# A change to a kernel

A Trainium2 kernel in raw Bass. Each change is traced through the code before it is run; then its result is given, and at the end why.

## The inputs

From the reference program:

~~~python
D_MODEL = 1024
BATCH = 1
SEQ = 256
DEPTH = 1
MLA_HEADS = 8
QK_NOPE_DIM = 64
QK_ROPE_DIM = 32
QK_HEAD_DIM = QK_NOPE_DIM + QK_ROPE_DIM
V_HEAD_DIM = 64
Q_LORA_RANK = 256
KV_LORA_RANK = 128
ROPE_THETA = 10000.0
Q_BLOCK = 128
MLA_OUT = MLA_HEADS * V_HEAD_DIM
MLA_IN = Q_LORA_RANK + KV_LORA_RANK + QK_ROPE_DIM
RWKV_HEADS = 8
RWKV_HEAD_DIM = 64
RWKV_DIM = RWKV_HEADS * RWKV_HEAD_DIM
DECAY_LORA = 64
ICLR_LORA = 64
VRES_LORA = 32
GATE_LORA = 128
RWKV_GN_EPS = 64e-5
RWKV_IN = 3 * RWKV_DIM + DECAY_LORA + ICLR_LORA + GATE_LORA
N_IN = MLA_IN + RWKV_IN
MIX_DIM = MLA_OUT + RWKV_DIM
N_EXPERTS = 32
TOP_K = 4
D_FF_EXPERT = D_MODEL
SWIGLU_LIMIT = 7.0
SWIGLU_ALPHA = 1.702
EXPERT_BLOCK = 128
DEEPNORM_ALPHA = (2 * DEPTH) ** 0.25
DEEPNORM_BETA = (8 * DEPTH) ** -0.25
LN_EPS = 1e-5
RMS_EPS = 1e-6
DEPTH_2 = 2
D_MIX = D_MODEL
HEAD_DIM = 64
FOX_WIDTH = D_MIX // 4
DIL_WIDTH = D_MIX // 4
HGRN_WIDTH = D_MIX // 2
FOX_HEADS = FOX_WIDTH // HEAD_DIM
HGRN_EXPAND = 128
def setup_inputs(seed=0):
    out = dict(first_inputs(seed))
    for name, value in second_inputs(seed + 1).items():
        if name != "x":
            out[name + "_2"] = value
    return out
def setup_inputs(seed=0):
    import zlib
    import numpy as np
    out = dict(_drawn_inputs(seed))
    spreads = {}
    factors = {'q_norm_g': 3.226,
     'kv_norm_g': 3.079,
     'mla_out_g': 2.913,
     'rwkv_w2': 4.918,
     'rwkv_a2': 3.145,
     'rwkv_k_k': 5.948,
     'rwkv_k_a': 5.257,
     'rwkv_gn_g': 4.098,
     'rwkv_gn_b': 4.517,
     'router_b': 3.451,
     'exp_b1': 7.83,
     'exp_b2': 5.177,
     'ffn1_norm_2': 4.718,
     'mix_norm_2': 4.033,
     'hgrn_lower_bounds_2': 32.443,
     'hgrn_out_norm_2': 24.764,
     'ffn2_norm_2': 5.658,
     'final_norm_2': 8.212}
    for name, (base, spread) in spreads.items():
        noise = np.random.default_rng([zlib.crc32(name.encode()), seed]).standard_normal(out[name].shape)
        drawn = base * np.exp(spread * noise) if base else spread * noise
        out[name] = jnp.asarray(drawn.astype(out[name].dtype))
    for name, factor in factors.items():
        out[name] = (out[name] * factor).astype(out[name].dtype)
    return out
~~~

## The kernel

This version passes the check below. Parts that the changes do not touch are left out, as marked.

~~~python
from contextlib import ExitStack
import numpy as np
import concourse.bass as bass
from concourse import mybir
ALU = mybir.AluOpType
ACT = mybir.ActivationFunctionType
F32 = mybir.dt.float32
F32R = mybir.dt.float32r
I32 = mybir.dt.int32
U8 = mybir.dt.uint8
AX_X = mybir.AxisListType.X
P = 128
# ... lines 13 to 15 left out
DC = D // P
# ... lines 17 to 32 left out
LAYERS = 2
# ... lines 34 to 37 left out
RING2 = 4
# ... lines 39 to 42 left out
FFN_UNITS, MIX_UNITS, WOUT_UNITS = 33, 14, 4
LAYER_UNITS = 2 * FFN_UNITS + MIX_UNITS + WOUT_UNITS
# ... lines 45 to 118 left out
    at, where = 0, {}
# ... lines 120 to 130 left out
ROWS_B = [("ln1_b", 8), ("c", 8), ("ln2_g", 8), ("ln2_b", 8), ("ffn1_norm_2", 16), ("mix_norm_2", 16),
          ("hgrn_lower_bounds_2", 8), ("hgrn_out_norm_2", 8), ("ffn2_norm_2", 16), ("final_norm_2", 8)]
def row_places(rows, base):
    at, out = base, {}
# ... lines 135 to 144 left out
        self.engine, self.sem, self.own, self.count = engine, sem, own, {}
# ... lines 146 to 152 left out
class Stage:
# ... lines 154 to 161 left out
    def sem(self, name):
        return self.pool[self.names.setdefault(name, len(self.names))]
    def __exit__(self, *e):
        self.block.__exit__(*e)
        if e[0] is None and self.names:
            first = self.pool[0].num
            assert [s.num for s in self.pool] == list(range(first, first + len(self.pool)))
            self.nc.all_engine_barrier(sems_to_clear=range(first, first + len(self.names)))
        return False
def build(nc, A, out, stop=None):
    with ExitStack() as ctx:
# ... lines 173 to 189 left out
        loaded2 = [ctx.enter_context(nc.semaphore(f"slot_loaded_2_{i}")) for i in range(RING2)]
# ... lines 191 to 271 left out
        with ExitStack() as c1, Stage(nc, pool) as S:
# ... lines 273 to 296 left out
            def tile_high(act, n):
                if n == 0:
                    act.wait_ge(sem("kv_loaded"), 16)
                elif n == 1:
# ... lines 301 to 332 left out
            def _(act):
# ... lines 334 to 349 left out
                for n in range(N_TILES):
# ... lines 351 to 368 left out
                    elif n == 6:
# ... lines 370 to 372 left out
                    elif n == 8:
                        act.wait_ge(sem("angles_ready"), 1)
                        st.tell(nc.scalar.activation(tab[turn_rows, 2:4, :], tab[turn_rows, 2:4, :], ACT.Sin), "tables")
                    elif n == 11:
# ... lines 377 to 380 left out
            def _(dve):
# ... lines 382 to 418 left out
                for n in range(N_TILES):
# ... lines 420 to 433 left out
                    elif n == 5:
                        rope_bounds(dve, st, *(tab[turn_rows, j, :] for j in range(4)))
                    elif n == 7:
                        dve.wait_ge(sem("latent_roots"), 1)
                        st.tell(nc.vector.reciprocal(roots[:, 0, :], roots[:, 0, :]), "latent_factors")
                    elif n == 8:
                        st.step(nc.vector.reciprocal(roots[:, 1, :], roots[:, 1, :]), "latent_factors")
                    elif n == 9:
# ... lines 442 to 444 left out
                    elif n == 10:
                        dve.wait_ge(sem("tables"), 1)
# ... lines 447 to 449 left out
                    elif n == 12:
# ... lines 451 to 852 left out
        with ExitStack() as c5, Stage(nc, pool) as S:
# ... lines 854 to 891 left out
            def _(pe):
# ... lines 893 to 1050 left out
                for c in range(NCH):
# ... lines 1052 to 1055 left out
                    if ph:
                        ins.then_inc(sem("u_ready"), 1)
# ... lines 1058 to 1134 left out
            def _(dve):
# ... lines 1136 to 1204 left out
                for a in range(TT):
                    dve.wait_ge(sem("u_ready"), a + 1)
# ... lines 1207 to 1279 left out
        def layer_norm(S, x, root, sq, banks, total=None):
# ... lines 1281 to 1320 left out
        with ExitStack() as c7, Stage(nc, pool) as S:
# ... lines 1322 to 1429 left out
            def _(dve):
# ... lines 1431 to 1436 left out
                for m in range(DC):
# ... lines 1438 to 1443 left out
                    elif m == DC - 1:
                        st.tell(nc.vector.tensor_tensor(total[:, :], total[:, :], xT[:, m, :], ALU.add), "x_added")
                    elif m:
# ... lines 1447 to 1491 left out
        with ExitStack() as c8:
# ... lines 1493 to 1502 left out
            with nc.Fori(0, n_passes) as p, Stage(nc, pool) as S:
# ... lines 1504 to 1535 left out
                def _(pe):
# ... lines 1537 to 1578 left out
                    def turn_units(e):
                        pe.wait_ge(sem("u_ready"), e + 1)
# ... lines 1581 to 1615 left out
                    def body(i, first=False):
                        up(i * 2 - 1, 1, i - 1)
                        if not first:
# ... lines 1619 to 1622 left out
                        if not first:
# ... lines 1624 to 1633 left out
                    body(1, first=True)
# ... lines 1635 to 1686 left out
                def _(dve):
# ... lines 1688 to 1702 left out
                    def units(e):
# ... lines 1704 to 1712 left out
                        nc.vector.tensor_tensor(lin[:, :], lin[:, :], sg[:, :], ALU.mult).then_inc(sem("u_ready"), 1)
# ... lines 1714 to 1725 left out
                    def body(i, first=False):
                        pick_rows(i)
                        up_done(i * 2 - 1)
                        if not first:
# ... lines 1730 to 1745 left out
                    body(1, first=True)
# ... lines 1747 to 1758 left out
        AHEAD = 2
        FOX_ROWS = 36
        ring2 = sb("ring2", [P, RING2, SLOT])
        w_bufs = [[t[:, k, :] for k in range(AHEAD + 1)] for t in (sb(f"w_{part}", [P, AHEAD + 1, SLOT], F32R) for part in ("high", "low"))]
# ... lines 1763 to 1767 left out
        fox_bias = sb("fox_bias", [FOX_ROWS, LAYERS])
        level_masks = sb("level_masks", [P, NLEV, P], U8)
        U_MIX = FFN_UNITS
        U_OUT = U_MIX + MIX_UNITS
        U_FFN2 = U_OUT + WOUT_UNITS
        U_ALL = LAYERS * LAYER_UNITS
# ... lines 1774 to 1776 left out
        BUFS = AHEAD + 1
# ... lines 1778 to 1781 left out
        def load2(sp, u):
            L, n = divmod(u, LAYER_UNITS)
            if u >= RING2:
                sp.wait_ge(low2, u - RING2 + 1)
            dst = ring2[:, u % RING2, :]
            if n < FFN_UNITS or n >= U_FFN2:
                which = "ffn1" if n < FFN_UNITS else "ffn2"
                mat, g = ffn_unit(n if n < FFN_UNITS else n - U_FFN2)
                w = A[f"{which}_w_{mat}_2"]
                if mat == "down":
                    dst = dst.rearrange("p (x n) -> p x n", x=2)
                    src = w[L, T * g:T * g + T, :].rearrange("(x p) n -> p x n", p=P)
                else:
                    dst = dst.rearrange("p (c n) -> p c n", c=DC)
                    src = w[L, :, T * g:T * g + T].rearrange("(c p) n -> p c n", p=P)
            else:
                dst = dst.rearrange("p (c n) -> p c n", c=DC)
                w, at = (A["w_in_2"], MIX_ORDER[n - U_MIX][2]) if n < U_OUT else (A["w_out_2"], T * (n - U_OUT))
                src = w[L, :, at:at + T].rearrange("(c p) n -> p c n", p=P)
            sp.dma_start(dst, src).then_inc(loaded2[u % RING2], 16)
        def split_high(act, u):
            act.wait_ge(loaded2[u % RING2], 16 * (u // RING2 + 1))
            if u >= BUFS:
                act.wait_ge(used2, u - BUFS + 1)
            nc.scalar.activation(w_bufs[0][u % BUFS], ring2[:, u % RING2, :], ACT.Copy).then_inc(high2, 1)
        def split_low(dve, u):
            dve.wait_ge(high2, u + 1)
            nc.vector.tensor_tensor(w_bufs[1][u % BUFS], ring2[:, u % RING2, :], w_bufs[0][u % BUFS].bitcast(F32), ALU.subtract).then_inc(low2, 1)
# ... lines 1810 to 1835 left out
        den = sb("den", [P, 2, TT])
        w_ff = sb("w_ff", [P, DC, 4])
        ff_parts = [sb(f"ff_{part}", [P, DC, FOX_ROWS], F32R) for part in ("high", "low")]
        one_less = sb("one_less", [P, 4])
        floor = sb("floor", [P, 4])
        soft = sb("soft", [P, 4, 4])
        open_gain = sb("open_gain", [P, 2, DC])
        squares = hT
        tmp = silu[:, :, :].rearrange("p g (a t) -> p (g a) t", a=2)
        o_sq = prods[:, :].rearrange("p (h t) -> p h t", h=4)
        o_hgrn = fgt
        at_ = hT[:, 2:8, :].rearrange("p c t -> p (c t)").rearrange("p (h b t) -> p h b t", h=4, b=3)
        fz = masked[0:FOX_ROWS, :, :].rearrange("p b n -> p (b n)").rearrange("p (r t) -> p r t", t=T)
        mix_parts = [[first_parts[part], hgrn_parts[part]] for part in range(2)]
        two_roots = root[:, :].unsqueeze(1).to_broadcast([P, 2, T])
        pair = lambda ap: ap.rearrange("p (a t) -> p a t", a=2)
        def mix_part(part, c):
            return mix_parts[part][c // 4][:, c % 4, :]
# ... lines 1854 to 1861 stand in the diff
                        nc.scalar.activation(h_parts[0][:, c, :], xT[:, c, :], ACT.Identity, scale=par(*gain(c))).then_inc(sem(f + "h_high"), 1)
                    nc.scalar.activation(squares[:, 2 * j:2 * j + 2, :], xT[:, 2 * j:2 * j + 2, :], ACT.Square).then_inc(sem(f + "squares"), 1)
            def part_low(dve, c):
                dve.wait_ge(sem(f + "h_high"), c + 1)
                nc.vector.scalar_tensor_tensor(h_parts[1][:, c, :], xT[:, c, :], par(*gain(c)), h_parts[0][:, c, :].bitcast(F32),
                                               ALU.mult, ALU.subtract).then_inc(sem(f + "h_low"), 1)
            def parts_low(dve, update):
                for j in range(4):
                    if update:
                        update(dve, j, f + "x_done")
                    if j:
                        part_low(dve, 2 * j - 2)
                        part_low(dve, 2 * j - 1)
                part_low(dve, 6)
                part_low(dve, 7)
            def add_up(pe):
                if on_vector:
                    pe.wait_ge(sem(f + "squares_added"), 3)
# ... lines 1880 to 1912 left out
            return parts_high, parts_low, add_squares, add_up, take_root, turn_root, first_unit
        def opening(S, f):
# ... lines 1915 to 1926 left out
            def scalar(act):
# ... lines 1928 to 1930 left out
                split_high(act, 0)
# ... lines 1932 to 1940 left out
                split_high(act, 1)
# ... lines 1942 to 1945 left out
            def vector(dve):
# ... lines 1947 to 1950 left out
                for k, name in enumerate(("ln2_g", "ln2_b")):
                    nc.vector.tensor_tensor(open_gain[:, k, :], par(name, 0, DC), par("ffn1_norm_2", 0, DC), ALU.mult)
# ... lines 1953 to 1962 left out
                for j in range(4):
                    xj = xT[:, 2 * j:2 * j + 2, :]
                    st.tell(nc.vector.tensor_tensor(xj, xj, root[:, :].unsqueeze(1).to_broadcast([P, 2, T]), ALU.mult), "scaled")
                    if j == 1:
                        split_low(dve, 0)
                for c in range(DC):
# ... lines 1969 to 1973 left out
                    nc.vector.scalar_tensor_tensor(h_parts[1][:, c, :], xT[:, c, :], par("ffn1_norm_2", c), h_parts[0][:, c, :].bitcast(F32),
                                                   ALU.mult, ALU.subtract).then_inc(sem(f + "h_low"), 1)
                split_low(dve, 1)
            return tensor, scalar, vector
        def closing(S, f, flip):
# ... lines 1979 to 1982 left out
            sums_at = bank[4 ^ flip]
            def turned(n):
                return bank[n ^ flip]
# ... lines 1986 to 2026 left out
            def vector(dve, next_update):
# ... lines 2028 to 2033 left out
                for m in range(3):
                    next_update(dve, m, f + "x_updated")
                add(1)
                next_update(dve, 3, f + "x_updated")
                add(2)
                dve.wait_ge(sem(f + "last_root"), 1)
                nc.vector.reciprocal(last_root, last_root).then_inc(sem(f + "last_rstd"), 1)
                dve.wait_ge(sem(f + "last_rstd"), 1)
                for half in range(2):
                    dve.wait_ge(sem(f + "y_turned"), 2 * half + 2)
                    nc.vector.tensor_scalar(y[:, 1, 512 * half:512 * half + 512], turned(2 * half + 1)[:, :], last_root[:, 1:2], None, ALU.mult
                                            ).then_inc(sem(f + "y_second"), 1)
            def sync(sp):
                out_rows = out[0].rearrange("(a p) d -> p a d", p=P)
                for half in range(2):
                    cols = slice(512 * half, 512 * half + 512)
                    for a, name in enumerate(("y_first", "y_second")):
                        sp.wait_ge(sem(f + name), half + 1)
# ... lines 2052 to 2061 stand in the diff
            def used_up_to(mat, g):
                return base_unit + unit[(mat, g)] + 1
            def bank_of(mat, g, x):
                return bank[(4 * (g % 2) + 2 * (mat == "up") + x) ^ flip]
            def halves_of(mat, g, part):
                first_bank = (4 * (g % 2) + 2 * (mat == "up")) ^ flip
                return psum[:, first_bank:first_bank + 2, T * part:T * part + T]
            def sums(m):
                return bank[m ^ flip]
            def pair_sums(m, part):
                first_bank = (2 * m) ^ flip
                return psum[:, first_bank:first_bank + 2, T * part:T * part + T]
            def add_low_sums(dve, m):
                if m < 3:
                    dve.wait_ge(sem(f + "low_ready"), m + 1)
                else:
                    dve.wait_ge(used2, used_up_to("down", G - 2))
                xm = xT[:, 2 * m:2 * m + 2, :]
                nc.vector.scalar_tensor_tensor(xm, pair_sums(m, 1), 0.5, xm, ALU.mult, ALU.add).then_inc(sem(f + "low_added"), 1)
            def next_update(dve, m, tell=None):
                dve.wait_ge(sem(f + "low_added"), m + 1)
                if m < 3:
                    dve.wait_ge(sem(f + "sum_ready"), m + 1)
                else:
                    dve.wait_ge(used2, used_up_to("down", G - 1))
                xm = xT[:, 2 * m:2 * m + 2, :]
                ins = nc.vector.scalar_tensor_tensor(xm, pair_sums(m, 0), 0.5, xm, ALU.mult, ALU.add)
                if tell:
                    ins.then_inc(sem(tell), 1)
            @S.block.tensor
            def _(pe):
                def high_weights(b, w_parts, at, moving, start):
                    return nc.tensor.matmul(b[:, :], w_parts[0][:, at:at + P], moving.rearrange("p a t -> p (a t)"), start=start, stop=False,
                                            skip_group_check=True)
                def low_weights(b, w_parts, at, moving, stop):
                    return nc.tensor.matmul(b[:, 0:T], w_parts[1][:, at:at + P], moving[:, 0, :], start=False, stop=stop, skip_group_check=True)
                def multiply(n):
                    u = base_unit + n
                    mat, g = kind[n]
# ... lines 2101 to 2107 stand in the diff
                            for k, (w, part) in enumerate(((0, 0), (1, 0), (0, 1))):
                                for x in range(2):
                                    at = D * x + P * m
                                    ins = nc.tensor.matmul(sums(m)[:, 0:T], w_parts[w][:, at:at + P], units[:, 2 * g + x, part, :],
                                                           start=False, stop=(k == 2 and x == 1), skip_group_check=True)
                            if m % 2 and m < DC - 1:
# ... lines 2114 to 2120 stand in the diff
                            for i, m in enumerate(tiles):
                                if g == 0 and i % 4 == 0:
                                    pe.wait_ge(sem(f + "up_taken"), G - 1 + i // 4)
                                for x in range(2):
                                    high_weights(sums(m), w_parts, D * x + P * m, units[:, 2 * g + x, :, :], g == 0 and x == 0)
                            if j == 0:
                                pe.wait_ge(low2, u + 1)
                            for m in tiles:
                                for x in range(2):
                                    ins = low_weights(sums(m), w_parts, D * x + P * m, units[:, 2 * g + x, :, :], False)
                            if len(groups) > 1 and j < 3:
                                ins.then_inc(sem(f + "low_ready"), 1)
                    elif n == 0:
                        passes = parts_of(w_parts, h_parts)
                        def one(k, c):
                            w, h = passes[k]
                            for x in range(2):
                                at = T * c + P * x
                                half = T * (k == 2)
                                ins = nc.tensor.matmul(bank_of(mat, g, x)[:, half:half + T], w[:, at:at + P], h[:, c, :],
                                                       start=(k == 0 and c == 0), stop=(k == 2 and c == DC - 1), skip_group_check=True)
                            return ins
                        ins = first_unit(pe, u, one)
                    else:
                        if n == 3:
                            pe.wait_ge(sem(f + "root"), 1)
                        if g >= 2:
                            pe.wait_ge(sem(f + mat + "_taken"), g - 1)
                        pe.wait_ge(high2, u + 1)
                        for c in range(DC):
                            for x in range(2):
                                high_weights(bank_of(mat, g, x), w_parts, T * c + P * x, h_both[:, c, :, :], c == 0)
                        pe.wait_ge(low2, u + 1)
                        for c in range(DC):
                            for x in range(2):
                                ins = low_weights(bank_of(mat, g, x), w_parts, T * c + P * x, h_both[:, c, :, :], c == DC - 1)
# ... lines 2157 to 2163 stand in the diff
                if closes:
                    closes[0](pe)
            @S.block.scalar
            def _(act):
                def lin_of(mat, g):
                    return silu[:, g % 2, :] if mat == "gate" else lin2[:, g % 2, :]
                def take_half(mat, g):
                    act.wait_ge(used2, used_up_to(mat, g))
                    if g >= 2:
                        act.wait_ge(sem(f + ("u_ready" if mat == "gate" else "u_made")), g - 1)
                    nc.scalar.activation(pair(lin_of(mat, g)), halves_of(mat, g, 1), ACT.Copy).then_inc(sem(f + mat + "_half"), 1)
                def activate(g):
                    act.wait_ge(sem(f + "gate_scaled"), g + 1)
                    nc.scalar.activation(silu[:, g % 2, :], silu[:, g % 2, :], ACT.Silu).then_inc(sem(f + "silu"), 1)
                def unit_high(g):
                    act.wait_ge(sem(f + "u_made"), g + 1)
                    nc.scalar.activation(units[:, 2 * g:2 * g + 2, 0, :], pair(silu[:, g % 2, :]), ACT.Copy).then_inc(sem(f + "u_high"), 1)
                def during(n):
                    mat, g = kind[n - 1]
                    if n > 2 and mat != "down":
# ... lines 2184 to 2189 stand in the diff
                        take_half("up", 0)
                        activate(0)
                        unit_high(0)
                    elif n > 2 and mat == "gate":
                        activate(g)
                    elif n > 2 and mat == "up":
# ... lines 2196 to 2207 stand in the diff
                    closes[2](act)
            @S.block.vector
            def _(dve):
                def join(mat, g, out):
                    dve.wait_ge(sem(f + mat + "_half"), g + 1)
                    nc.vector.tensor_tensor(pair(out), pair(out), halves_of(mat, g, 0), ALU.add).then_inc(sem(f + mat + "_taken"), 1)
                    dve.wait_ge(sem(f + mat + "_taken"), g + 1)
                def scale_gate(g):
                    join("gate", g, silu[:, g % 2, :])
                    nc.vector.tensor_tensor(pair(silu[:, g % 2, :]), pair(silu[:, g % 2, :]), two_roots, ALU.mult
                                            ).then_inc(sem(f + "gate_scaled"), 1)
                def scale_silu(g):
                    dve.wait_ge(sem(f + "silu"), g + 1)
                    nc.vector.tensor_tensor(pair(silu[:, g % 2, :]), pair(silu[:, g % 2, :]), two_roots, ALU.mult).then_inc(sem(f + "silu_scaled"), 1)
                def make_units(g):
                    join("up", g, lin2[:, g % 2, :])
                    dve.wait_ge(sem(f + "silu_scaled"), g + 1)
                    u = silu[:, g % 2, :]
                    nc.vector.tensor_tensor(u, u, lin2[:, g % 2, :], ALU.mult).then_inc(sem(f + "u_made"), 1)
                def unit_low(g):
                    dve.wait_ge(sem(f + "u_high"), g + 1)
                    nc.vector.tensor_tensor(units[:, 2 * g:2 * g + 2, 1, :], pair(silu[:, g % 2, :]), units[:, 2 * g:2 * g + 2, 0, :].bitcast(F32),
                                            ALU.subtract).then_inc(sem(f + "u_ready"), 1)
                def during(n):
                    mat, g = kind[n - 1]
                    if n > 2 and mat == "gate":
                        unit_low(g - 1)
                        scale_gate(g)
                    elif n > 2 and mat == "up":
                        scale_silu(g)
                        make_units(g)
                    elif n > 2 and g == 0:
# ... lines 2240 to 2246 stand in the diff
                        scale_gate(0)
                        scale_silu(0)
                        make_units(0)
                    if n == FFN_UNITS - 2:
                        for m in range(3):
# ... lines 2252 to 2270 stand in the diff
        VALUED = {8: 0, 9: 1, 10: 2, 11: 3, 13: 4}
        LEVEL_AT = 4
        TILE_OF = {"fq": 0, "fk": 2, "dq": 4, "dk": 6}
        UNIT_BANK = (0, 1, 2, 3, 2, 3, 2, 3, 2, 3, 3, 3, 2, 3)
        OUT_BANK = (2, 3, 0, 1)
        def mixing(S, f, L, base_unit, flip, update):
            sem = S.sem
            parts_high, parts_low, add_squares, add_up, take_root, turn_root, first_unit = phase(
                S, f, lambda c: ("mix_norm_2", L * DC + c), False, 4 ^ flip, False)
            bk = [bank[i ^ flip] for i in range(8)]
            on_act = [n for n, (name, _, _) in enumerate(MIX_ORDER) if name in ("fv", "dv", "hi")]
            on_dve = [n for n in range(MIX_UNITS) if n not in on_act]
            out_unit = base_unit + MIX_UNITS
            def taken(engine, n):
                if n in on_act:
                    engine.wait_ge(sem(f + "act_took"), on_act.index(n) + 1)
                else:
# ... lines 2288 to 2293 left out
            def _(pe):
                def multiply(n):
                    name, j, _ = MIX_ORDER[n]
                    u = base_unit + n
# ... lines 2298 to 2421 left out
                ins_left = [DC] * WOUT_UNITS
# ... lines 2423 to 2473 left out
            def _(act):
                st = Steps(act, sem, f + "act_step")
                def take(n):
# ... lines 2477 to 2479 left out
                    if n in on_act:
                        act.wait_ge(used2, base_unit + n + 1)
# ... lines 2482 to 2486 left out
                    elif name == "hf":
# ... lines 2488 to 2490 left out
                    elif name == "hq":
                        act.wait_ge(sem(f + "dve_took"), on_dve.index(n) + 1)
                        nc.scalar.activation(flat(qp[:, two, :]), flat(qp[:, two, :]), ACT.Silu).then_inc(sem(f + "q_acted"), 1)
                    elif name == "hg":
# ... lines 2495 to 2523 left out
                parts_high(act)
                for n in range(MIX_UNITS):
# ... lines 2526 to 2531 left out
                    split_high(act, base_unit + n + AHEAD)
# ... lines 2533 to 2539 left out
                        st.tell(nc.scalar.activation(fz[:, 1, :], fz[:, 1, :], ACT.Ln, bias=1.0), f + "log_ready")
                    if VALUED.get(n - 1, 0) % 2:
                        mix_high(VALUED[n - 1] // 2)
                take_turned(5)
                split_high(act, out_unit + 2)
                exps(6)
                take_hgrn(0)
                take_hgrn(1)
                take(13)
                take_turned(6)
                mix_high(2)
                exps(7)
                hgrn_roots(0)
                hgrn_roots(1)
                take_turned(7)
                hgrn_high(0)
                hgrn_high(1)
# ... lines 2557 to 2563 stand in the diff
                st = Steps(dve, sem, f + "dve_step")
                joined = [fgt[:, :, :].rearrange("p h t -> p (h t)")]
                free = [0]
                cos2 = rope2[:, 0:1, :].to_broadcast([P, 2, T])
                sin2 = rope2[:, 1:2, :].to_broadcast([P, 2, T])
                def take(n):
                    if n not in on_dve:
                        return
                    name, j, _ = MIX_ORDER[n]
                    dve.wait_ge(used2, base_unit + n + 1)
                    dst = {"hf": fgt, "hq": qp, "hg": hg}.get(name, qk)
                    t0 = TILE_OF.get(name, 2 * j)
                    st.tell(nc.vector.tensor_tensor(dst[:, t0:t0 + 2, :], pair(bk[UNIT_BANK[n]][:, :]), two_roots, ALU.mult), f + "dve_took")
                def bounds(j):
                    dve.wait_ge(sem(f + "f_acted"), j + 1)
                    for h in (2 * j, 2 * j + 1):
                        nc.vector.tensor_scalar(fgt[:, h, :], fgt[:, h, :], one_less[:, h:h + 1], floor[:, h:h + 1], ALU.mult, ALU.add)
                        ins = nc.vector.tensor_scalar(kr[:, h, :], kr[:, h, :], one_less[:, h:h + 1], None, ALU.mult)
                    st.step(ins, f + "bounded")
                def forget_logits():
                    dve.wait_ge(sem(f + "ff_ready"), 1)
                    st.step(nc.vector.tensor_tensor(fz[:, 0, :], bk[5][0:FOX_ROWS, 0:T], root[0:FOX_ROWS, :], ALU.mult))
                    st.step(nc.vector.tensor_scalar(fz[:, 0, :], fz[:, 0, :], fox_bias[:, L:L + 1], None, ALU.add))
# ... lines 2587 to 2650 left out
                    st.tell(nc.vector.tensor_copy(at_[:, :, 1, :], bk[6][:, :].rearrange("p (h t) -> p h t", h=4)), f + "at_ready")
                def hgrn_norm(j):
                    oj, sj = flat(o_hgrn[:, 2 * j:2 * j + 2, :]), flat(o_sq[:, 2 * j:2 * j + 2, :])
                    dve.wait_ge(sem(f + "o_roots"), j + 1)
                    st.step(nc.vector.reciprocal(sj, sj))
                    st.step(nc.vector.tensor_tensor(oj, oj, sj, ALU.mult))
                    dve.wait_ge(sem(f + "g_acted"), j + 1)
                    for h in (2 * j, 2 * j + 1):
                        st.tell(nc.vector.scalar_tensor_tensor(o_hgrn[:, h, :], o_hgrn[:, h, :], par("hgrn_out_norm_2", 4 * L + h), hg[:, h, :],
                                                               ALU.mult, ALU.mult), f + "hgrn_made")
                def hgrn_low(c):
                    dve.wait_ge(sem(f + "hgrn_high"), c + 1)
                    st.tell(nc.vector.tensor_tensor(mix_part(1, 4 + c), o_hgrn[:, c, :], mix_part(0, 4 + c).bitcast(F32), ALU.subtract), f + "hgrn_low")
                dve.wait_ge(sem(f + "ff_loaded"), 16)
                for at in (0, 32):
                    ins = nc.vector.tensor_copy(ff_parts[0][:, :, at:at + 4], w_ff[:, :, :])
                st.step(ins)
                for at in (0, 32):
# ... lines 2669 to 2674 stand in the diff
                    if n - 1 in SCORED:
                        soften(SCORED[n - 1])
                    if n >= 3:
                        take(n - 1)
                    if n - 1 == 9:
                        rotate(0)
                    if n - 1 == 10:
                        rotate(1)
                    if n - 1 in SCORED:
                        scale(SCORED[n - 1])
                    split_low(dve, base_unit + n + AHEAD)
                    if n == 2:
                        turn_root(dve)
                        take(0)
                        take(1)
                        forget_logits()
                    if n == 3:
                        dve.wait_ge(sem(f + "r_turned"), 1)
# ... lines 2693 to 2696 left out
                        forget_sums()
                    if 0 <= n - 1 - LEVEL_AT < NLEV:
                        level(n - 1 - LEVEL_AT)
                    if VALUED.get(n - 1, 0) % 2:
                        mix_low(VALUED[n - 1] // 2)
                    if n == 13:
                        take_cross()
                soften(6)
                take(13)
                scale(6)
                split_low(dve, out_unit + 2)
                mix_low(2)
                soften(7)
                scale(7)
                hgrn_norm(0)
                hgrn_low(0)
                hgrn_low(1)
                hgrn_norm(1)
# ... lines 2715 to 2721 stand in the diff
                xm = flat(xT[:, 2 * m:2 * m + 2, :])
                ins = nc.vector.tensor_tensor(xm, bk[OUT_BANK[m]][:, :], xm, ALU.add)
                if tell:
                    ins.then_inc(sem(tell), 1)
            return next_update
        def tables(S):
            sem = S.sem
            def scalar(act):
                act.wait_ge(sem("angles_ready"), 1)
                nc.scalar.activation(rope2[:, :, :], rope2[:, :, :], ACT.Sin)
                act.wait_ge(sem("bounds_shifted"), 1)
                nc.scalar.activation(soft[:, 0:2, :], soft[:, 0:2, :], ACT.Exp).then_inc(sem("bounds_exp"), 1)
            def vector(dve, part):
                st = Steps(dve, sem, f"table_step{part}")
                scratch = masked[:, :, :].rearrange("p b n -> p (b n)")
                posf, angle, turns = scratch[:, 0:T], scratch[:, T:2 * T], scratch[:, 2 * T:3 * T]
                raw = par("hgrn_lower_bounds_2", 0, 8).rearrange("p (l c) -> p l c", l=LAYERS)
                if part == 0:
                    dve.wait_ge(small, SMALL_MLA + 16 * 4)
                    nc.vector.tensor_copy(flat(level_masks[:, :, :]), levels)
                    st.step(nc.vector.tensor_copy(posf, posi2[:, :]))
                    rope_turns(dve, st, posf, const("freq_dil"), angle, turns)
                elif part == 1:
                    rope_bounds(dve, st, angle, turns, rope2[:, 0, :], rope2[:, 1, :])
                elif part == 2:
                    nc.vector.tensor_copy(pick_fox[:, :, :], const("pick_head").rearrange("p (h t) -> p h t", h=4))
                    nc.vector.tensor_scalar(fox_parts[:, :], const("pick_head")[:, 0:T], 0.0, None, ALU.mult)
                    for part_ in ff_parts:
                        ins = nc.vector.tensor_scalar(part_[:, :, :], const("ones")[:, 0:DC].unsqueeze(2).to_broadcast([P, DC, FOX_ROWS]), 0.0, None, ALU.mult)
                    st.step(ins)
                    st.step(nc.vector.tensor_tensor(soft[:, 2, :], raw[:, 0, :], raw[:, 1, :], ALU.max))
                    st.step(nc.vector.tensor_tensor(soft[:, 0:2, :], raw, soft[:, 2:3, :].to_broadcast([P, 2, 4]), ALU.subtract), "bounds_shifted")
                else:
                    dve.wait_ge(sem("bounds_exp"), 1)
                    st.step(nc.vector.tensor_tensor(soft[:, 2, :], soft[:, 0, :], soft[:, 1, :], ALU.add))
                    st.step(nc.vector.reciprocal(soft[:, 2, :], soft[:, 2, :]))
                    st.step(nc.vector.tensor_tensor(soft[:, 0:2, :], soft[:, 0:2, :], soft[:, 2:3, :].to_broadcast([P, 2, 4]), ALU.mult))
                    st.step(nc.vector.tensor_tensor(soft[:, 3, :], soft[:, 0, :], soft[:, 1, :], ALU.add))
                    st.step(nc.vector.tensor_tensor(lower[:, 0, :], soft[:, 0, :], soft[:, 0, :], ALU.subtract))
# ... lines 2761 to 2766 stand in the diff
                flip = 4 * L
                closes = closing(S, "z_", flip ^ 4) if L == LAYERS - 1 else None
                @S.block.sync
                def _(sp):
                    if L == 0:
                        for u in range(RING2):
                            load2(sp, u)
                        sp.dma_start(posi2[:, :], A["positions_2"].to_broadcast([P, T])).then_inc(small, 16)
                        sp.dma_start(levels, A["const_levels"]).then_inc(small, 16)
                        sp.wait_ge(S.sem("bias_cleared"), 1)
                        for row in (0, 32):
# ... lines 2778 to 2792 stand in the diff
          "exp_b1", "exp_w2", "exp_b2", "ln2_g", "ln2_b", "positions_2", "ffn1_norm_2", "ffn1_w_gate_2",
          "ffn1_w_up_2", "ffn1_w_down_2", "mix_norm_2", "w_in_2", "fox_forget_bias_2", "hgrn_lower_bounds_2",
          "hgrn_out_norm_2", "w_out_2", "ffn2_norm_2", "ffn2_w_gate_2", "ffn2_w_up_2", "ffn2_w_down_2", "final_norm_2"]
def param_rows(inputs):
    rows = np.zeros((2 * P, P), np.float32)
    for table in (ROWS_A, ROWS_B):
        for name, n in table:
            rows[AT[name]:AT[name] + n] = np.asarray(inputs[name]).reshape(n, P)
    return rows
def side_by_side(parts):
    return np.concatenate([np.asarray(a, np.float32) for a in parts.values()], 1)
def kernel(**inputs):
    import concourse.bacc as bacc
    from concourse.bass_utils import run_bass_kernel_spmd as run
    nc = bacc.Bacc("TRN2", target_bir_lowering=False, num_devices=1, dynamic_dma_scratch_size=2048)
    packed = {name for name, _ in ROWS_A + ROWS_B}
    arrays = {name: np.ascontiguousarray(inputs[name]) for name in INPUTS if name not in packed}
# ... lines 2810 to 2820 left out
~~~

## The check

Each version is built for the chip and then run in the instruction-level simulator with its race detector on. The run must end, and the outputs must be finite and agree with the reference within bounds. A version can fail by a data race, a semaphore race, a deadlock, NaN or inf, wrong values, a read of memory that it has not written, or a refusal by the build. The simulator fills memory that was never written with NaN and refuses most reads of bytes that still belong to an earlier tile. The race detector takes semaphore waits and drains, with what follows from them, as order. Queue order serves between TensorE's matmuls and transposes, except in the row-tile case below; on another engine it does not order a compute instruction's write after an earlier compute instruction's read, whatever the distance. It also counts as data races, when nothing orders them, two engines on one PSUM bank and 32-partition quadrant, reads included; two matmuls from different row tiles of one tiling mode into one bank and quadrant; and two Pool instructions in which different Q7 cores both read or both write the same 16 partitions, the cores being counted from each operand's start partition. A wait on an engine's compute instruction covers its earlier compute instructions. Most reads of SBUF or PSUM bytes last written under another tensor's name are refused, padding included.

## Change 1, to the kernel above

~~~diff
--- before.py
+++ after.py
@@ -1854,8 +1854,10 @@
         def phase(S, f, gain, first, total_bank, on_vector):
             sem = S.sem
             total = bank[total_bank][:, 0:T]
-            def parts_high(act):
+            def parts_high(act, between=None):
                 for j in range(4):
+                    if j == 2 and between:
+                        between()
                     if not first:
                         act.wait_ge(sem(f + "x_done"), j + 1)
                     for c in (2 * j, 2 * j + 1):
@@ -2052,10 +2054,12 @@
                         sp.dma_start(out_rows[:, a, cols], y[:, a, cols]).then_inc(sem(f + "stored"), 16)
                 sp.wait_ge(sem(f + "stored"), 64)
             return tensor, gains, scalar, vector, sync
-        def ffn(S, f, L, base_unit, norm_name, first, flip, update, after, tables=None, opens=None, closes=None):
+        def ffn(S, f, L, base_unit, norm_name, flip, update, first_split, tables=None, opens=None, closes=None,
+                span=range(FFN_UNITS)):
             sem = S.sem
             parts_high, parts_low, add_squares, add_up, take_root, turn_root, first_unit = phase(
-                S, f, lambda c: (norm_name, L * DC + c), first, 7 ^ flip, True)
+                S, f, lambda c: (norm_name, L * DC + c), bool(opens), 7 ^ flip, True)
+            begins = span[0] == 0
             G = FT // 2
             kind = [ffn_unit(n) for n in range(FFN_UNITS)]
             unit = {k: n for n, k in enumerate(kind)}
@@ -2101,7 +2105,8 @@
                     w_parts = [part[u % BUFS] for part in w_bufs]
                     if mat == "down" and g == G - 1:
                         pe.wait_ge(low2, u + 1)
-                        pe.wait_ge(sem(f + "u_ready"), g + 1)
+                        if begins:
+                            pe.wait_ge(sem(f + "u_ready"), g + 1)
                         for m in range(DC):
                             if m % 2 == 0:
                                 pe.wait_ge(sem(f + "low_added"), m // 2 + 1)
@@ -2114,7 +2119,8 @@
                                 ins.then_inc(sem(f + "sum_ready"), 1)
                     elif mat == "down":
                         pe.wait_ge(high2, u + 1)
-                        pe.wait_ge(sem(f + "u_ready"), g + 1)
+                        if begins:
+                            pe.wait_ge(sem(f + "u_ready"), g + 1)
                         order = (4, 5, 6, 7, 0, 1, 2, 3) if g == 0 else range(DC)
                         groups = [order[2 * j:2 * j + 2] for j in range(4)] if g == G - 2 else [order]
                         for j, tiles in enumerate(groups):
@@ -2157,7 +2163,7 @@
                     ins.then_inc(used2, 1)
                 if opens:
                     opens[0](pe)
-                for n in range(FFN_UNITS):
+                for n in span:
                     multiply(n)
                     if n == 1:
                         add_up(pe)
@@ -2184,6 +2190,8 @@
                         take_half(mat, g)
                     if base_unit + n + AHEAD < U_ALL:
                         split_high(act, base_unit + n + AHEAD)
+                    if tables and n == FFN_UNITS - 2:
+                        tables[0](act)
                     if n == 2:
                         take_root(act)
                         take_half("gate", 0)
@@ -2196,12 +2204,12 @@
                         unit_high(g)
                 if opens:
                     opens[1](act)
-                else:
+                elif begins and first_split:
                     parts_high(act)
-                for n in range(FFN_UNITS):
+                elif begins:
+                    parts_high(act, lambda: split_high(act, base_unit + 1))
+                for n in span:
                     during(n)
-                    if tables and n == FFN_UNITS - 1:
-                        tables[0](act)
                     if closes and n == FFN_UNITS - 3:
                         closes[1](act)
                 if closes:
@@ -2240,7 +2248,7 @@
                         unit_low(G - 1)
                     if n == FFN_UNITS - 1:
                         add_low_sums(dve, 3)
-                    if base_unit + n + AHEAD < U_ALL:
+                    if n < FFN_UNITS - 1 and base_unit + n + AHEAD < U_ALL:
                         split_low(dve, base_unit + n + AHEAD)
                     if n == 2:
                         turn_root(dve)
@@ -2252,19 +2260,17 @@
                             add_low_sums(dve, m)
                 if opens:
                     opens[2](dve)
-                else:
+                elif begins:
                     parts_low(dve, update)
-                for n in range(FFN_UNITS):
+                    split_low(dve, base_unit + 1)
+                for n in span:
                     during(n)
                     if n == 0:
                         add_squares(dve)
-                    if tables and n >= FFN_UNITS - 4:
-                        tables[1](dve, n - (FFN_UNITS - 4))
+                    if tables and FFN_UNITS - 5 <= n < FFN_UNITS - 1:
+                        tables[1](dve, n - (FFN_UNITS - 5))
                 if closes:
                     closes[3](dve, next_update)
-                elif not after:
-                    for m in range(4):
-                        next_update(dve, m)
             return next_update
         SCORED = {6: 0, 7: 1, 8: 2, 9: 3, 11: 4, 12: 5, 13: 6}
         TURNED = {7: 0, 8: 1, 9: 2, 10: 3, 12: 4, 13: 5}
@@ -2557,7 +2563,7 @@
                 mix_high(3)
                 hgrn_high(2)
                 hgrn_high(3)
-                for n in range(1, WOUT_UNITS):
+                for n in range(1, WOUT_UNITS - 1):
                     split_high(act, out_unit + n + AHEAD)
             @S.block.vector
             def _(dve):
@@ -2669,6 +2675,7 @@
                     ins = nc.vector.tensor_tensor(ff_parts[1][:, :, at:at + 4], w_ff[:, :, :], ff_parts[0][:, :, at:at + 4].bitcast(F32), ALU.subtract)
                 st.tell(ins, f + "ff_low")
                 parts_low(dve, update)
+                split_low(dve, base_unit + 1)
                 nc.vector.tensor_scalar(one_less[:, :], lower[:, L, :], -1.0, 1.0, ALU.mult, ALU.add)
                 nc.vector.tensor_scalar(floor[:, :], lower[:, L, :], LB_FLOOR, None, ALU.max)
                 for n in range(MIX_UNITS):
@@ -2715,7 +2722,7 @@
                 mix_low(3)
                 hgrn_low(2)
                 hgrn_low(3)
-                for n in range(1, WOUT_UNITS):
+                for n in range(1, WOUT_UNITS - 1):
                     split_low(dve, out_unit + n + AHEAD)
             def next_update(dve, m, tell=None):
                 dve.wait_ge(used2, out_unit + m + 1)
@@ -2761,6 +2768,16 @@
                     st.step(nc.vector.tensor_tensor(lower[:, 1, :], soft[:, 3, :], soft[:, 0, :], ALU.subtract))
                     st.step(nc.vector.tensor_scalar(lower[:, :, :], lower[:, :, :], 0.0, 1.0 - 1e-6, ALU.max, ALU.min))
             return scalar, vector
+        HANDOVER = FFN_UNITS - 6
+        LOADS_SPLIT = LAYER_UNITS - FFN_UNITS + HANDOVER + AHEAD + RING2
+        def begin_layer(S, L, update):
+            at = L * LAYER_UNITS
+            flip = 4 * L
+            update = ffn(S, "f_", L, at, "ffn1_norm_2", flip, update, True, tables(S) if L == 0 else None, opening(S, "f_") if L == 0 else None)
+            return mixing(S, "m_", L, at + U_MIX, flip, update)
+        def end_layer(S, f, L, update, span, closes=None):
+            return ffn(S, f, L, L * LAYER_UNITS + U_FFN2, "ffn2_norm_2", 4 * L ^ 4, update, False, closes=closes, span=span)
+        update = None
         for L in range(LAYERS):
             with Stage(nc, pool) as S:
                 at = L * LAYER_UNITS
@@ -2778,15 +2795,14 @@
                             sp.dma_start(fox_bias[row:row + 4, :], A["fox_forget_bias_2"].rearrange("l h -> h l"), allow_slow_non_contiguous=True
                                          ).then_inc(small, 16)
                     sp.dma_start(w_ff[:, :, :], A["w_in_2"][L, :, 768:772].rearrange("(c p) n -> p c n", p=P)).then_inc(S.sem("m_ff_loaded"), 16)
-                    for u in range(at + RING2, min(at + LAYER_UNITS + RING2, U_ALL)):
+                    for u in range(at - LAYER_UNITS + LOADS_SPLIT if L else RING2, at + LOADS_SPLIT if L < LAYERS - 1 else U_ALL):
                         load2(sp, u)
                     if closes:
                         closes[4](sp)
-                update = ffn(S, "f_", L, at, "ffn1_norm_2", True, flip, None, True, tables(S) if L == 0 else None, opening(S, "f_") if L == 0 else None)
-                update = mixing(S, "m_", L, at + U_MIX, flip, update)
-                ffn(S, "g_", L, at + U_FFN2, "ffn2_norm_2", False, flip ^ 4, update, False, closes=closes)
-            if stop == f"layer{L}":
-                return
+                if L:
+                    update = end_layer(S, "t_", L - 1, None, range(HANDOVER, FFN_UNITS))
+                update = begin_layer(S, L, update)
+                end_layer(S, "g_", L, update, range(HANDOVER if L < LAYERS - 1 else FFN_UNITS), closes)
 INPUTS = ["x", "c", "positions", "emb_ln_g", "emb_ln_b", "ada_w", "ada_b", "w_in", "q_norm_g", "w_uq", "kv_norm_g",
           "w_uk", "w_uv", "mla_out_g", "rwkv_mu", "rwkv_w0", "rwkv_w2", "rwkv_a0", "rwkv_a2", "rwkv_g2", "rwkv_k_k",
           "rwkv_k_a", "rwkv_r_k", "rwkv_gn_g", "rwkv_gn_b", "w_o", "ln1_g", "ln1_b", "router_w", "router_b", "exp_w1",
~~~

### Trace

1. The hunks in order.
 - `parts_high` gains `between`, called at j == 2.
 - `ffn` drops `first` and `after`, gains `first_split` and `span`, and sets `begins`.
 - PE waits on `u_ready` in down units only if `begins`; the PE loop runs over `span`.
 - ACT: `tables[0]` moves from n = 32 to n = 31, inside `during`; `parts_high` may carry `split_high(base_unit + 1)`.
 - DVE: no `split_low` at n = 32, a `split_low(base_unit + 1)` after `parts_low`; `tables[1]` runs at n = 28..31; the closing loop of `next_update` goes.
 - Mixing: both split tails are `range(1, 3)`, and `split_low(base_unit + 1)` follows `parts_low`.
 - Driver: `HANDOVER`, `LOADS_SPLIT`, `begin_layer`, `end_layer`, a changed load range, and `stop` no longer used.

2. Which units fall in the late span? `HANDOVER` = 33 - 6 = 27. `ffn_unit` is left out. With three matrices, G = 11. `bank_of` covers banks 0..7 and `sums(m)` also covers 0..7, so the downs cannot interleave with gate and up; `pe.wait_ge(sem(f + "up_taken"), G - 1 + i // 4)` for g == 0 agrees. The downs are therefore units 22..32, and 27..32 are g = 5..10. Gate and up work ends in stage 0, `unit_low(G - 1)` included, before the stage barrier. Dropping `u_ready` for "t_" leaves the barrier as the order for `units`.

3. Does any "t_" wait count on stage 0 increments that were cleared? PE at g = 9 increments `t_low_ready` three times. DVE at n = 31 waits for 1, 2, 3, and each `add_low_sums` increments `t_low_added`. At n = 32 the fourth waits on `used2` >= 51 + 31 + 1 = 83, the ordinal of unit 82. PE at g = 10 waits `t_low_added` 1..4 and increments `t_sum_ready` at m = 1, 3, 5. `next_update` waits for 1..3, then `used2` >= 84. All these are produced inside stage 1, and `used2`, `high2`, `low2` and `loaded2` stand outside the pool names being cleared.

4. High splits by unit. Stage 0: the opening gives 0 and 1, `f_` gives 2..34 (n = 0..32), so mixing units 33 and 34 are ready. The mixing loop gives 35..48 (out units 47, 48 among them), then `out_unit + 2` = 49, then the tail gives 50 and 51. `g_` has base 51 and `first_split` False, so `between` gives 52, then n = 0..26 gives 53..79. Stage 1: `t_` n = 27..32 gives 80..85. `f_` at base 84 has `first_split` True and starts from 86. No unit is missing or doubled.

5. Low splits by unit. The opening gives 0, 1; `f_` n = 0..31 gives 2..33; mixing gives 34 after `parts_low`, then 35..48, 49, 50, 51. `g_` gives 52 after `parts_low`, then 53..79. `t_` n = 27..31 gives 80..84; `f_` gives 85, then 86 on. The order matches the absolute count `low2` >= u + 1 used by PE. For the last layer, units up to 167 are split at n = 30, where `base_unit + n + AHEAD < U_ALL` stops it.

6. Loads. `LOADS_SPLIT` = 84 - 33 + 27 + 2 + 4 = 84. Stage 0 loads 0..83; load 83 waits `low2` >= 80, reached by `split_low(79)`. Stage 1 runs `range(84 - 84 + 84, 168)`; load 84 waits for 81, reached by the first `t_` split. Loads 80..83 may still be in flight at the barrier, but each consumer waits its `loaded2` slot value, for example 16 * 21 for unit 80.

7. Can `between` close a cycle? `split_high(52)` waits `used2` >= 50 (out units up to 49 done). Those need low splits up to 49, already emitted by DVE. The load of 52 waits `low2` >= 49, also met. `first_unit` of `g_` uses unit 51, split in the tail on both engines. ACT then goes on to `x_done` 3, whose update waits `used2` >= 50 as well. No loop forms.

8. Can the late low split block? In `f_` after "t_", DVE waits `h_high`, which ACT produces after `split_high(85)`. That waits `used2` >= 83 and load 85, which waits `low2` >= 82; DVE issued up to split 84 (count 85) earlier. PE unit 83 needs `low2` 84, met at n = 30, and `low_added` 4, issued before `parts_low`. Overwriting `w_bufs[1]` is ordered because `high2` follows ACT's `used2` wait.

9. Do the updates and the new `f_` phase clash in PSUM? `end_layer` for layer 0 has flip `4 * 0 ^ 4` = 4; the pairs are banks 4-5, 6-7, 0-1, 2-3. `f_` of layer 1 also has flip 4: unit 0 writes 4-5, after h chunk 0, which needs `f_x_done` 1 and hence the read of 4-5 and its earlier low read. Unit 1 takes 6-7, unit 2 0-1, and the squares total takes bank 7 ^ 4 = 3, all after the full `parts_low` through `h_low` or `squares_added`. Unit 3 into 2-3 waits `root`. The lines of `first_unit` are left out; mixing and `g_` use it with updates in the same pair order.

10. Is xT read too soon? `bool(opens)` is False for layer 1 `f_`, so `parts_high` waits `f_x_done`, incremented by `next_update(dve, j, f + "x_done")`. Layer 0 `f_` still uses the opening, which supplies `split_low(dve, 1)` itself.

11. Partial sums over the barrier: stage 0 leaves g = 0..4 in PSUM, and g = 5 starts with `start` False because `g == 0 and x == 0` fails. The Trainium skill's PSUM page says the written bits change only by TensorE instructions, so accumulation goes on. Nothing else touches PSUM between the spans.

12. Tables. DVE parts 0..3 run at n = 28..31. ACT `tables[0]` comes after `split_high(base + 33)` at n = 31, and waits for parts 1 and 2 (n = 29, 30). DVE `during(31)` waits `high2` for that same split, issued before `tables[0]`; then part 3 waits `bounds_exp`. The reverse order would have needed care; this one closes. PE unit 31 needs low split 31, made at n = 29. The Sin on `rope2` precedes the Exp whose increment part 3 waits on, so mixing reads finished tables.

13. The closing keeps its flip: layer 1 `g_` has 4 ^ 4 = 0, and `closing` gets 0. Stage 1 takes about four more pool names (`t_low_ready`, `t_low_added`, `t_sum_ready`, `f_x_done`); the pool size is left out, so that stays a small residual risk.

14. Weighing: no printed line yields a missing split, an unmet wait or an unordered bank. The riskiest new access is the layer 1 `f_` reading xT and reusing banks 4-5 straight after the handed-over downs, closed by `f_x_done` together with `act.wait_ge(sem(f + "x_done"), j + 1)`. The forecast is a pass.

Verdict before the run: it passes the check (chance of passing: 86 in 100).

### Result

The version passed the check. It also gave the right result on a Trainium2 chip.

## Why change 1 passed

A near version deadlocked:

~~~text
DeadlockException: Deadlock detected!
simulate(): machine quiescent with 50 timeline(s) still parked — deadlock:
  core 0 I-10046: parked on SemWait { wait: SyncWait { sync_type: semaphore, id: 113, ant_name: Some("stage1"), wait_mode: sem_ge_imm, wait_value: Some(1), wait_reg: None }, receive_overhead_ns: 0 }
  core 0 I-14916: parked on SemWait { wait: SyncWait { sync_type: semaphore, id: 196, ant_name: Some("stage84"), wait_mode: sem_ge_imm, wait_value: Some(1), wait_reg: None }, receive_overhead_ns: 29 }
~~~

From that version to this one:

~~~diff
--- before.py
+++ after.py
@@ -2249,5 +2249,5 @@
                     if n == FFN_UNITS - 1:
                         add_low_sums(dve, 3)
-                    if n < FFN_UNITS - 1:
+                    if n < FFN_UNITS - 1 and base_unit + n + AHEAD < U_ALL:
                         split_low(dve, base_unit + n + AHEAD)
                     if n == 2:
~~~

The version holds because every split has a unit behind it. The easiest place to lose that was the rewritten guard `if n < FFN_UNITS - 1 and base_unit + n + AHEAD < U_ALL:`. `U_ALL` is 2 * 84 = 168. In layer 1 the last `ffn` has `base_unit` 84 + 51 = 135. At n = 30 it splits unit 167, the last one; at n = 31 the sum is 168 and the second condition stops it.

The near version kept only `n < FFN_UNITS - 1`. At n = 31 its DVE called `split_low(dve, 168)`, whose `dve.wait_ge(high2, u + 1)` asks for 169. ACT still has `if base_unit + n + AHEAD < U_ALL:` before `split_high`, so `high2` ends at 168 and DVE stays parked. `add_low_sums` for m = 0, 1, 2, which comes later in the same `during(31)`, and for m = 3 at n = 32 are never reached, so PE never gets even the first `low_added`, and the closing never finishes.

The message names `stage1` and `stage84`, each waited on for 1, but neither the engine nor `high2`. These are likely waits behind the stuck one. The rule comes from the code: a wait needs as many increments as it asks for.

The trace in hindsight. The forecast was right. Step 5 decided it: it placed the last low split, 167, at n = 30 and named the condition that stops the next one. Step 4 gives the matching high splits. The run settles the step 13 doubt about the pool, since the stage was entered and finished, and the near version's message already prints a `stage84`. Step 2 inferred the down units 22..32 with `ffn_unit` left out, and step 9 leaned on the unprinted lines of `first_unit`. The pass agrees with both without showing them.

To carry over. When a prefetch loop's guard is rewritten on one of two paired engines, work out the last index each engine reaches in the last layer. Check that the consumer never waits for a unit that the producer's own guard skips.
